# A change to a kernel

A Trainium2 kernel in raw Bass. Each change is traced through the code before it is run; then its result is given, and at the end why.

## The inputs

From the reference program:

~~~python
D_MODEL = 1024
BATCH = 1
SEQ = 512
DEPTH = 1
HEAD_DIM = 64
N_HEADS_A = 8
N_KV_A = 2
N_HEADS_B = 8
N_KV_B = 2
WIDTH_A = N_HEADS_A * HEAD_DIM
WIDTH_B = N_HEADS_B * HEAD_DIM
MIX_WIDTH = WIDTH_A + WIDTH_B
Q_BLOCK = 128
WINDOW = 128
GRID_W = 64
ROPE_THETA = 10000.0
EPS = 1e-6
D_FF = ((8 * D_MODEL + 3 * 256 - 1) // (3 * 256)) * 256
IN_COLS = (N_HEADS_A + 2 * N_KV_A + N_HEADS_B + 2 * N_KV_B) * HEAD_DIM
SPLITS = tuple(int(s) for s in np.cumsum([WIDTH_A, N_KV_A * HEAD_DIM, N_KV_A * HEAD_DIM,
                                           WIDTH_B, N_KV_B * HEAD_DIM])[:])
CHUNK = 64
MIX_WIDTH_2 = D_MODEL
ATTN_WIDTH = MIX_WIDTH_2 // 2
N_HEADS = 8
HEAD_DIM_2 = ATTN_WIDTH // N_HEADS
POOL_WIDTH = MIX_WIDTH_2 - ATTN_WIDTH
POOL_WINDOWS = (2, 4, 8, 16)
N_POOL_GROUPS = len(POOL_WINDOWS)
POOL_GROUP = POOL_WIDTH // N_POOL_GROUPS
IN_WIDTH = 3 * ATTN_WIDTH + N_HEADS + POOL_WIDTH
D_FF_2 = -(-(8 * D_MODEL) // (3 * 256)) * 256
def setup_inputs(seed=0):
    out = dict(first_inputs(seed))
    for name, value in second_inputs(seed + 1).items():
        if name != "x":
            out[name + "_2"] = value
    return out
def setup_inputs(seed=0):
    import zlib
    import numpy as np
    out = dict(_drawn_inputs(seed))
    spreads = {}
    factors = {'sink_b': 8.0}
    for name, (base, spread) in spreads.items():
        noise = np.random.default_rng([zlib.crc32(name.encode()), seed]).standard_normal(out[name].shape)
        drawn = base * np.exp(spread * noise) if base else spread * noise
        out[name] = __import__('jax').numpy.asarray(drawn.astype(out[name].dtype))
    for name, factor in factors.items():
        out[name] = (out[name] * factor).astype(out[name].dtype)
    return out
~~~

## The kernel

This version passes the check below. Parts that the changes do not touch are left out, as marked.

~~~python
from contextlib import ExitStack
import numpy as np
import concourse.bass as bass
from concourse import mybir
ACT = mybir.ActivationFunctionType
ALU = mybir.AluOpType
AX = mybir.AxisListType
F32 = mybir.dt.float32
F32R = mybir.dt.float32r
BF16 = mybir.dt.bfloat16
EPS = 1e-6
NEG = -3.0e38
D = 1024
FF = 2816
NF = FF // 128
BASE = 16640
NRAW = 3
NSPLIT = 4
WCOLS = 1056
G_PRE, G_POST, G_FPRE, G_FPOST, G_N1, G_N2, G_A, G_B, G_PS = 0, 8, 16, 24, 32, 40, 48, 52, 56
# ... lines 21 to 49 left out
        for need, fn, sig, by in self.ops:
# ... lines 51 to 58 left out
def rope_and_masks():
# ... lines 60 to 63 left out
    right = np.where(c <= r, 0.0, NEG).astype(np.float32)
    upper = (r <= c).astype(np.float32)
    count = np.zeros((128, 4, 16), np.float32)
    for g in range(4):
# ... lines 68 to 74 stand in the diff
    f1 = (theta ** (-np.arange(32, dtype=np.float64) / 32)).astype(np.float32)
    row, col = np.floor(t / 64).astype(np.float32), (t % 64).astype(np.float32)
    ax = np.concatenate([row[:, None] * fa[None], col[:, None] * fa[None]], axis=1)
    a1 = t[:, None] * f1[None]
    tabs = []
    for ang in (ax, a1):
        cs, sn = np.cos(ang.astype(np.float64)), np.sin(ang.astype(np.float64))
        for full in (np.concatenate([cs, cs], 1), np.concatenate([-sn, sn], 1)):
            tabs.append(full.astype(np.float32).reshape(4, 128, 64).transpose(1, 0, 2).reshape(128, 256))
    small = np.concatenate([left, right, upper, count.reshape(128, 64), sel], axis=1)
    return ident, np.ascontiguousarray(small), np.ascontiguousarray(np.concatenate(tabs, axis=1))
def program(nc, x_t, gain_cols, w_in, q_norm_a, k_norm_a, sink_b, w_out, w_gate, w_up, w_down, w_in_2, b_forget_2,
# ... lines 87 to 89 left out
    def sg(name):
        if name not in signals:
            signals[name] = Signal(ctx.enter_context(nc.semaphore(name)))
        return signals[name]
    PE, SCA, VEC, POOL, SP = (Queue(n) for n in ("pe", "act", "dve", "pool", "sp"))
# ... lines 95 to 97 left out
    XT = sb("XT", [128, 8, 512], F32, o_xt)
    HH = sb("HH", [128, 8, 512], F32R, o_hh)
    HL = sb("HL", [128, 8, 512], F32R, o_hl)
    o_raw = 49152
    RAW = [sb(f"RAW{i}", [128, WCOLS], F32, o_raw + 4224 * i) for i in range(NRAW)]
    o_w = o_raw + 4224 * NRAW
    WH = [sb(f"WH{i}", [128, WCOLS], F32R, o_w + 8448 * i) for i in range(NSPLIT)]
    WL = [sb(f"WL{i}", [128, WCOLS], F32R, o_w + 8448 * i + 4224) for i in range(NSPLIT)]
# ... lines 106 to 112 left out
    ONES = const("ONES", [128, 128], F32, 512)
    UPPER = const("UPPER", [128, 128], F32, 512)
# ... lines 115 to 119 left out
    ICNT = const("ICNT", [128, 4, 16], F32, 256)
    SEL = const("SEL", [128, 8], F32R, 32)
    SKB = const("SKB", [128, 8], BF16, 16)
    BF = const("BF", [128, 8], F32, 32)
    HALF = const("HALF", [128, 1], F32, 4)
    RN = const("RN", [128, 4], F32, 16)
# ... lines 126 to 129 left out
    DEN = const("DEN", [128, 8], F32, 32)
# ... lines 131 to 133 left out
    SKT = const("SKT", [128, 8], F32, 32)
# ... lines 135 to 137 left out
    def rg(name, shape, dt, off):
        t = sb(name, shape, dt, o_r + off)
        n = 4 if dt != BF16 else 2
        for s in shape[1:]:
            n *= s
        assert off + n <= REG, (name, off + n, REG)
        return t
# ... lines 145 to 147 left out
    OR = rg("OR", [128, 8, 512], F32, 16384)
    QS = rg("QS", [128, 8, 512], F32R, 32768)
# ... lines 150 to 161 left out
    KLN = rg("KLN", [128, 4, 256], F32R, 28672)
    STK = rg("STK", [128, 4, 4, 128], F32R, 102528)
# ... lines 164 to 168 left out
    FFH = rg("FFH", [128, NF, 512], F32R, 8192)
    FFL = rg("FFL", [128, NF, 512], F32R, 8192 + 2048 * NF)
# ... lines 171 to 175 left out
    NSUM2 = rg("NSUM2", [128, 512], F32, o_n + 10240)
    R2 = rg("R2", [128, 512], F32, o_n + 12288)
    MIX2 = sb("MIX2", [128, 8, 512], F32, o_hl)
    QS2 = rg("QS2", [128, 8, 512], F32R, 16384)
    K1B = rg("K1B", [128, 8, 512], F32R, 32768)
    K2B = rg("K2B", [128, 4, 512], F32R, 49152)
    VSB = rg("VSB", [128, 8, 4, 128], F32R, 57344)
# ... lines 183 to 203 stand in the diff
    JNK = rg("JNK", [128, 512], F32, o_n + 4096)
    SSF = rg("SSF", [128, 8], F32, o_n + 6144)
    SSG = rg("SSG", [128, 4], F32, o_n + 6176)
    RFN = rg("RFN", [128, 4], F32, o_n + 6208)
    B = [ctx.enter_context(nc.psum_tensor(f"B{i}", [128, 512], F32)) for i in range(8)]
    bank_free = [[] for _ in range(8)]
    def f32(ap):
        return ap.bitcast(F32)
    chunks = []
    def wchunk(w, k0, nk, c0, nc_):
# ... lines 214 to 218 left out
    for kh in range(2):
        wchunk2(w_in, 4 * kh, 4, 512, 1280)
        wchunk2(w_in, 4 * kh, 4, 640, 1408)
    for c0 in (0, 256, 768, 1024):
        for kh in range(2):
            wchunk(w_in, 4 * kh, 4, c0, 256)
    for kh, mps in ((0, (0, 1, 2)), (1, (0, 1, 2))):
        for mp in mps:
            wchunk(w_out, 4 * kh, 4, 256 * mp, 256)
    for kh in range(2):
        wchunk(w_out, 4 * kh, 4, 768, 256)
    def ffn_chunks(wg, wu, interleave):
        for p in range(NF // 2):
            order = [(w, kh) for kh in range(2) for w in (wg, wu)] if p == 0 and interleave else \
                [(w, kh) for w in (wg, wu) for kh in range(2)]
            for w, kh in order:
                wchunk(w, 4 * kh, 4, 256 * p, 256)
    ffn_chunks(w_gate, w_up, True)
    KD = [(k, min(4, NF - k)) for k in range(0, NF, 4)]
    for mp in range(4):
        for k0, nk in KD:
            wchunk(w_down, k0, nk, 256 * mp, 256)
# ... lines 241 to 247 stand in the diff
    for kh, mps in ((1, (0, 1, 2)), (0, (0, 1, 2))):
        for mp in mps:
            wchunk(w_out_2, 4 * kh, 4, 256 * mp, 256)
    for kh in (1, 0):
        wchunk(w_out_2, 4 * kh, 4, 768, 256)
# ... lines 253 to 256 left out
    class Weights:
# ... lines 258 to 261 left out
        def view(self, t, j):
            _, nk, n = chunks[j]
            return t[:, :nk * n].rearrange("p (k c) -> p k c", k=nk)
        def load(self):
# ... lines 266 to 269 left out
            dst = self.view(RAW[j % NRAW], j)
# ... lines 271 to 276 left out
        def split(self):
# ... lines 278 to 280 left out
            _, nk, n = chunks[j]
            raw, hi, lo = (t[:, :nk * n] for t in (RAW[j % NRAW], WH[j % NSPLIT], WL[j % NSPLIT]))
# ... lines 283 to 294 left out
        def ahead(self, n):
            self.flush()
            while self.loaded < min(n, len(chunks)) and self.load():
                pass
            while self.split_n < min(n, len(chunks)):
                if not self.split():
                    break
                if not self.defer:
                    self.flush()
                self.load()
            while self.load():
                pass
        def take(self, more=2):
            j = self.next
            self.next += 1
            while self.split_n <= j:
                if not self.split():
                    self.flush()
                    if self.split_n <= j and not self.split():
                        assert self.load()
            if j not in self.lo or not more:
                self.flush()
            while self.load():
                pass
            if more:
                self.ahead(j + 1 + more)
            assert self.split_n > j
            return j, self.view(WH[j % NSPLIT], j), self.view(WL[j % NSPLIT], j), [self.hi[j], self.lo[j]]
    W = Weights()
    def mm3(dst, sta, mov, start, stop, *waits, sig=None):
        (sh, sl), (mh, ml) = sta, mov
        PE(lambda e: e.matmul(dst, sh, mh, start=start, stop=False), *waits)
        PE(lambda e: e.matmul(dst, sh, ml, start=False, stop=False))
        return PE(lambda e: e.matmul(dst, sl, mh, start=False, stop=stop), sig=sig)
    def transpose(dst, src, *waits, sig=None):
        n = src.shape[0]
        return PE(lambda e: e.transpose(dst, src, IDENT[0:n, 0:n]), *waits, sig=sig)
# ... lines 332 to 359 left out
    ld_bf = POOL(lambda e: e.dma_start(BF[:, :], b_forget_2[0:1, :].broadcast_to([128, 8])), sig=sg("dma_bf"), by=16)
# ... lines 361 to 363 left out
    def gcol(g, k):
        return GC[:, g + k:g + k + 1]
# ... lines 366 to 369 left out
    def prep(kt):
        hi = SCA(lambda e: e.activation(HH[:, kt, :], XT[:, kt, :], ACT.Copy, scale=gcol(G_PRE, kt)),
# ... lines 372 to 402 left out
        A.consts = VEC(lambda e: e.tensor_copy(SEL[:, :], CSM[:, 448:456]), sig=sg("dve_c"))
# ... lines 404 to 407 left out
        s3 = VEC(lambda e: e.tensor_tensor(SKT[0:1, :], SKT[0:1, :], SKT2[0:1, :], ALU.subtract), s2, s2b,
                 sig=sg("dve_sk"))
        A.sink_ready = VEC(lambda e: e.tensor_copy(SKB[64:65, :], SKT[0:1, :]), s3, sig=sg("dve_sk"))
# ... lines 411 to 424 left out
        A.tables = tk
    class Bag:
        pass
    A = Bag()
# ... lines 429 to 446 left out
    for kt in range(4):
# ... lines 448 to 450 left out
    for kt in range(4, 8):
# ... lines 452 to 454 left out
    def rstd_tokens(sums, n, bank, done):
        nb = sums.shape[1] // 128
        i = rstd_use[0]
        rstd_use[0] += 1
        v, r = RSC[:, i, 0:nb], RSC[:, i, 4:4 + nb]
        for b in range(nb):
            m = PE(lambda e, b=b: e.matmul(B[bank][:, b:b + 1], sums[:, 128 * b:128 * b + 128], ONES[:, 0:1],
                                           start=True, stop=True), done, ones_ready, bank_free[bank],
                   sig=sg("pe_misc") if b == nb - 1 else None)
        a = VEC(lambda e: e.tensor_scalar(v, B[bank][:, 0:nb], 1.0 / n, EPS, ALU.mult, ALU.add), m, sig=sg("dve_row"))
        bank_free[bank] = [a]
        return r, POOL(lambda e: e.tensor_tensor(r, v, half_col([128, nb]), ALU.pow), a, sig=sg("pool_row"))
    def rstd_rows(dst, r, done, bank, dst_free):
        nb = r.shape[1]
        for b in range(nb):
            m = PE(lambda e, b=b: e.matmul(B[bank][:, 128 * b:128 * b + 128], r[:, b:b + 1].to_broadcast([128, 128]),
                                           IDENT[:, :], start=True, stop=True), done, ld_ident, bank_free[bank],
                   sig=sg("pe_misc") if b == nb - 1 else None)
        c = VEC(lambda e: e.tensor_copy(dst, B[bank][:, 0:128 * nb]), m, dst_free, sig=sg("dve_row"))
        bank_free[bank] = [c]
        return c
    def nat_rstd(r, done):
        a = VEC(lambda e: e.tensor_copy(RN[:, :], r), done, sig=sg("dve_rn"))
        return VEC(lambda e: e.tensor_scalar(RN8[:, :], RN[:, :], 0.125, None, ALU.mult), a, sig=sg("dve_rn"))
    r_nat = rstd_tokens(XSUM, D, 5, xs["sum"])
    other_constants()
    kv_mm(7)
    rn = nat_rstd(*r_nat)
    t_ring = [3, 4]
    t_count = [0]
    def t_bank():
        bk = t_ring[t_count[0] % 2]
        t_count[0] += 1
        return bk
    A.q_ready, A.k_ready, A.v_ready = {}, None, None
    A.qraw_free = A.wb_free = A.stk_free = None
    A.qs_free = {}
    def v_evac(banks, vs, r, h0, nh, step, done, waits):
        for bk in sorted({bk for bk, _ in banks}):
            mine = [(b, B[bk][:, off:off + 64 * nh].rearrange("p (h c) -> p h c", c=64))
                    for b, (bank, off) in enumerate(banks) if bank == bk]
            for b, src in mine:
                hi = SCA(lambda e, src=src, b=b: e.activation(vs[:, h0:h0 + nh, b, 0:64], src, ACT.Copy,
                                                              scale=r[:, b:b + 1]), done, waits, sig=sg("act_v"))
            for b, src in mine:
                tok = VEC(lambda e, src=src, b=b: e.scalar_tensor_tensor(
                    vs[:, h0:h0 + nh, b, 64:128], src, r[:, b:b + 1], f32(vs[:, h0:h0 + nh, b, 0:64]),
                    ALU.mult, ALU.subtract), hi, waits, sig=sg("dve_v"))
            bank_free[bk] = [tok]
        return tok
    def rope(kind, banks, done, slot, turn_banks):
        n_a = {"qa": 4, "qb": 0, "k": 2}[kind]
        scale = RN8 if kind == "qb" else RN
        ev = []
# ... lines 509 to 545 left out
        for h0, nh, t1, t2 in parts:
# ... lines 547 to 558 left out
        A.qraw_free = ta
        yield
        rot = VEC(lambda e: e.tensor_tensor(WA[:, :, :], WA[:, :, :], WB[:, :, :], ALU.add), ta, sig=sg("dve_q"))
        A.wb_free = rot
# ... lines 563 to 599 left out
        A.stk_free = tr
# ... lines 601 to 605 left out
    def nat_proj(banks, hs, res):
        for kh in range(2):
            j, wh, wl, wt = W.take()
            n = wh.shape[2]
            for k in range(4):
                kt = 4 * kh + k
                for b in range(4):
                    bk, off = banks[b]
                    tok = slice(128 * b, 128 * b + 128)
                    t = mm3(B[bk][:, off:off + n], (HH[:, kt, tok], HL[:, kt, tok]), (wh[:, k, :], wl[:, k, :]),
                            kt == 0 and off == 0, kt == 7 and (off > 0 or n > 256), hs[kt], wt, bank_free[bk] if kt == 0 else None,
                            sig=sg("pe_proj") if (k == 3 and b == 3) else None)
                    if b % 2:
                        yield
            W.free[j] = t
        res.append(t)
    PJ = [(6, 0), (6, 256), (7, 0), (7, 256)]
    def q_group(kind, slot, turn_banks=(6, 7)):
        res = []
        yield from nat_proj(PJ, h_ready, res)
        yield from rope(kind, PJ, res[0], slot, turn_banks)
    def drain(gen):
        for _ in gen:
            pass
    KB = [(0, 0), (0, 256), (1, 0), (1, 256)]
    VB = [(2, 0), (2, 256), (3, 0), (3, 256)]
    A.v_ready = v_evac(VB, VS, RN, 0, 4, None, kv_done, rn)
    A.wb_free = A.stk_free = [rn, A.consts, A.tables]
# ... lines 634 to 647 left out
    drain(kgen)
    proj4 = q_group("qb", 8)
    proj5 = q_group("qb", 12)
    drain(proj0)
# ... lines 652 to 771 left out
    def filler(gens):
        live = list(gens)
        def go(n):
            while n > 0 and live:
                try:
                    next(live[0])
                    n -= 1
                except StopIteration:
                    live.pop(0)
        return go
# ... lines 782 to 814 left out
        src = OR[:, 4 * g:4 * g + 4, :]
# ... lines 816 to 822 left out
        A.sq4_free = s
# ... lines 824 to 837 left out
        A.rw_free = n
    A.sq4_free = A.rw_free = None
    def late_a():
        A.h_free = (signals["pe_proj"], signals["pe_proj"].value)
        yield from group_norm(0, G_A, 6, A.h_free)
    def spread(plan):
        given = [0] * len(plan)
        def go(i):
            for p, (gen, s0, s1, n) in enumerate(plan):
                if s0 <= i < s1:
                    want = -(-n * (i + 1 - s0) // (s1 - s0))
                    while given[p] < want:
                        given[p] += 1
                        next(gen, None)
                if i == s1 - 1:
                    drain(gen)
        return go
# ... lines 855 to 871 left out
    def tr_mm(dst, chunk, k, m, h, kt, cols, start, stop, *waits, sig=None):
        j, wh, wl, wt = chunk
        hh, hl = h
        return mm3(dst, (wh[:, k, 128 * m:128 * m + 128], wl[:, k, 128 * m:128 * m + 128]),
                   (hh[:, kt, cols], hl[:, kt, cols]), start, stop, wt, *waits, sig=sig)
    ALLC = slice(0, 512)
    HALVES = [slice(0, 256), slice(256, 512)]
    class PostNorm:
# ... lines 880 to 909 left out
        def half(self, hf, bank, done):
            cols = HALVES[hf]
# ... lines 912 to 933 left out
            for kt in range(8):
# ... lines 935 to 938 left out
                xx = VEC(lambda e, kt=kt, n=n: e.tensor_tensor(XT[:, kt, cols], XT[:, kt, cols], NU[n][:, :], ALU.add),
# ... lines 940 to 943 left out
                hi = SCA(lambda e, kt=kt: e.activation(HH[:, kt, cols], XT[:, kt, cols], ACT.Copy,
                                                       scale=gcol(self.gn, kt)), xx, self.h_free[hf], sig=sg("act_h"))
                def lo(kt=kt, hi=hi, xx=xx):
# ... lines 947 to 950 left out
                if kt == 0:
                    sums = SCA(lambda e: e.activation(NSUM2[:, cols], XT[:, 0, cols], ACT.Square), xx, self.work_free,
                               sig=sg("act_xsq"))
                else:
                    z = kt % 2
                    q = SCA(lambda e, kt=kt, z=z: e.activation(NSQ[z][:, 0:256], XT[:, kt, cols], ACT.Square), xx,
                            self.nsq[z], sig=sg("act_xsq"))
                    sums = POOL(lambda e, z=z: e.tensor_tensor(NSUM2[:, cols], NSUM2[:, cols], NSQ[z][:, 0:256], ALU.add),
                                q, sums, sig=sg("pool_xsum"))
                    self.nsq[z] = sums
                self.sums2[hf] = sums
# ... lines 962 to 968 stand in the diff
            for ch, k0, nk in groups:
                for k in range(nk):
                    for m in range(2):
                        t = tr_mm(B[banks[hf]][:, 256 * m:256 * m + 256], ch, k, m, src, k0 + k, HALVES[hf],
                                  fresh and n == 0 and m == 0, n == tot - 1 and m == 1, ready[k0 + k],
                                  bank_free[banks[hf]] if n == 0 and fresh else None,
# ... lines 975 to 981 left out
        drain(tail(0))
        c0 = pn.half(0, banks[0], last[0])
        next(c0)
        for i, _ in enumerate(tail(1)):
# ... lines 986 to 989 left out
        c1 = pn.half(1, banks[1], last[1])
# ... lines 991 to 993 left out
        next(c1)
        for kt in range(8):
            while pn.h[kt][0] is None:
                next(c0)
            if kt == 1:
                pairs[1] = take_next(POOL)
            if kt in (3, 5):
                next(c1)
            mm_next(0, kt, pairs[kt // 4])
# ... lines 1003 to 1009 stand in the diff
        W.lo_queue = VEC
        return r
    OH = (HH, HL)
    mpb = {0: (6, 7), 1: (0, 1), 2: (2, 3)}
    gb = group_norm(1, G_B, 4, A.h_free)
    drain(gb)
    bank_w = {}
    for kh in range(2):
        for mp in range(3):
            ch = W.take()
# ... lines 1020 to 1030 left out
    for mp in range(3):
# ... lines 1032 to 1045 left out
    barrier(post1, [(ch_a, 0, 4), (ch_b, 4, 4)], OH, hs_o, (4, 5), True, take2, ffn_half)
    def glu(fi, n, cols, pg, pu, r, done, free, it):
# ... lines 1048 to 1052 left out
        lv = FFL[:, fi:fi + n, cols] if n > 1 else FFL[:, fi, cols]
# ... lines 1054 to 1058 left out
        hi = SCA(lambda e: e.activation(hv, view(tu), ACT.Copy), f, free, sig=sg("act_ff"))
        lo = VEC(lambda e: e.tensor_tensor(lv, view(tu), f32(hv), ALU.subtract), hi, f, sig=sg("dve_ff"))
# ... lines 1061 to 1063 left out
    def ffn_pair(p, h_tok, bset, between):
        for gu in range(2):
            for kh in range(2):
                ch = W.take()
# ... lines 1068 to 1076 left out
    def ffn(h_tok, sums, first, f_free, sets):
        F.ts_free, F.tu_free = [f_free, f_free], [f_free, f_free]
        f_ready = [None] * NF
# ... lines 1080 to 1087 left out
        for p in range(1, NF // 2):
            bset = sets[p % 2]
            t = ffn_pair(p, h_tok, bset, between1 if p == 1 else lambda i: None)
            for m in range(2):
                a, b_, lo = glu(2 * p + m, 1, ALLC, B[bset[m]], B[bset[2 + m]], R2, [t, st["r2"]], f_free, m)
# ... lines 1093 to 1097 left out
    def first1(f_ready, r2):
        for hf in range(2):
            bg, bu = 2 * hf, 2 * hf + 1
            a, b_, lo = glu(0, 2, HALVES[hf], B[bg], B[bu], R2, [pair0[0], pair0[1], r2], f_free1, hf)
            bank_free[bg], bank_free[bu] = [a], [b_]
            f_ready[0] = f_ready[1] = lo
    f_ready, ff_end, _ = ffn(lambda kt: post1.h[kt], lambda: post1.sums2, first1, f_free1, [(0, 1, 2, 3), (4, 5, 6, 7)])
    FS = (FFH, FFL)
# ... lines 1106 to 1108 left out
    post2 = PostNorm(MIX2, G_FPOST, G_N1, [ff_end], nsum_free, (0, 1), None, True, [ff_end, ff_end])
    dpb = {0: (4, 5), 1: (6, 7), 2: (0, 1)}
    for mp in range(3):
        for k0, nk in KD:
            ch = W.take()
# ... lines 1114 to 1122 left out
    for k0, nk in KD[:3]:
        ch = W.take()
# ... lines 1125 to 1132 left out
        W.free[ch[0]] = t
    tail_ch = [(W.take(2 if i == 0 else 0), k0, nk) for i, (k0, nk) in enumerate(KD[3:])]
    qk_t = {}
    def qk_half(hf, kt, chs):
        for which in range(2):
            j, wh, wl, wt = chs[which]
            bk = (4 + which) if hf == 0 else (6 + which)
            for bb in range(2):
                b = 2 * hf + bb
                tok = slice(128 * b, 128 * b + 128)
                t = mm3(B[bk][:, 256 * bb:256 * bb + 256], (HH[:, kt, tok], HL[:, kt, tok]),
                        (wh[:, kt % 4, :], wl[:, kt % 4, :]), kt == 0 and bb == 0, kt == 7 and bb == 1, wt,
                        post2.h[kt][hf], bank_free[bk] if kt == 0 else None,
                        sig=sg("pe_proj") if (kt % 4 == 3 and bb == 1) else None)
# ... lines 1147 to 1157 stand in the diff
    A2.stk_free = chain_end
    A2.kln_free = chain_end
# ... lines 1160 to 1174 stand in the diff
        st = STK2[:, :, :, :].rearrange("p b (h s) c -> p b h s c", s=2)
        for bk in sorted({bk for bk, _ in banks}):
            mine = [(b, s, B[bk][:, off:off + 256].rearrange("p (h s c) -> p h s c", s=2, c=64)[:, :, s, :])
                    for b, (bank, off) in enumerate(banks) if bank == bk for s in range(2)]
            for b, s, src in mine:
                hi = SCA(lambda e, b=b, s=s, src=src: e.activation(
                    st[:, b, :, s, 64 * s:64 * s + 64], src, ACT.Copy, scale=RN8[:, b:b + 1]),
                    done, rn2, A2.stk_free, sig=sg("act_q"))
            yield
            for b, s, src in mine:
                lo = VEC(lambda e, b=b, s=s, src=src: e.scalar_tensor_tensor(
                    st[:, b, :, s, 64 - 64 * s:128 - 64 * s], src, RN8[:, b:b + 1],
                    f32(st[:, b, :, s, 64 * s:64 * s + 64]), ALU.mult, ALU.subtract), hi, A2.stk_free, rn2,
                    sig=sg("dve_q"))
            bank_free[bk] = [lo]
            yield
        def ready(evs):
            for h in range(4):
# ... lines 1193 to 1211 stand in the diff
        def ready(evs):
            A2.kln_free = A2.stk_free
            for h in range(4):
                A2.k_ready[h0 + h] = evs
# ... lines 1216 to 1250 stand in the diff
    ex = SCA(lambda e: e.activation(FL1[:, :, :], FL1[:, :, :], ACT.Exp, scale=-1.0), t1, sig=sg("act_f"))
    w1 = v(lambda e: e.tensor_scalar(FL2[:, :, :], FL1[:, :, :], 1.0, None, ALU.add), ex)
    ln = SCA(lambda e: e.activation(FL3[:, :, :], FL2[:, :, :], ACT.Ln), w1, sig=sg("act_f"))
    d1 = v(lambda e: e.scalar_tensor_tensor(FL1[:, :, :], FL2[:, :, :], -1.0, FL1[:, :, :], ALU.add, ALU.subtract), w1)
    rc = v(lambda e: e.reciprocal(FL2[:, :, :], FL2[:, :, :]), d1, ln)
# ... lines 1256 to 1280 stand in the diff
        for b in range(4):
            u = Unit()
            u.h, u.b, u.pair = h, b, 2 * h + b // 2
            s = h % 2
            u.kb, u.n = 0, 128 * (b + 1)
            u.width = u.n
            u.q = QS2[:, h, 128 * b:128 * b + 128]
            u.qh = QS2[64 * s:64 * s + 64, h, 128 * b:128 * b + 128]
            u.k1 = K1B[:, h, 0:u.n]
# ... lines 1290 to 1297 stand in the diff
            units2.append(u)
    att2 = Attention(units2, PRB, OTB, VSB)
    mix_ready = [None] * 8
# ... lines 1301 to 1317 stand in the diff
                    kt = 4 * kh + k
                    for m in range(2):
                        bk = 6 + m
                        t = tr_mm(B[bk][:, :], ch, k, m, (HH, HL), kt, ALLC, kt == 0, kt == 7, h2r[kt],
                                  bank_free[bk] if kt == 0 else None, sig=sg("pe_u") if k == 3 else None)
                        yield
# ... lines 1324 to 1416 stand in the diff
        hi = SCA(lambda e: e.activation(HH[:, m, :], XT[:, m, :], ACT.Copy, scale=gcol(G_N2, m)), x3[m], sig=sg("act_h"))
        h3[m] = VEC(lambda e: e.scalar_tensor_tensor(HL[:, m, :], XT[:, m, :], gcol(G_N2, m), f32(HH[:, m, :]),
                                                     ALU.mult, ALU.subtract), hi, x3[m], sig=sg("dve_h"))
        if m == 0:
            s3[0] = SCA(lambda e: e.activation(NSUM2[:, :], XT[:, 0, :], ACT.Square), x3[0], ur_done, sig=sg("act_xsq"))
        else:
            i = m % 2
            q = SCA(lambda e: e.activation(NSQ[i][:, :], XT[:, m, :], ACT.Square), x3[m], nsq_free[i], a_free,
                    sig=sg("act_xsq"))
            s3[0] = POOL(lambda e: e.tensor_tensor(NSUM2[:, :], NSUM2[:, :], NSQ[i][:, :], ALU.add), q, s3[0],
                         sig=sg("pool_xsum"))
# ... lines 1428 to 1442 stand in the diff
        kh, gu = c // 2, c % 2
        for k in range(4):
            kt = 4 * kh + k
            for m in range(2):
                bk = 2 * gu + m
                t = tr_mm(B[bk][:, :], ch, k, m, (HH, HL), kt, ALLC, kt == 0, kt == 7, h3[kt],
                          bank_free[bk] if kt == 0 else None, sig=sg("pe_ff") if (k == 3 and m == 1) else None)
        W.free[ch[0]] = t
    def first2(f_ready, r2):
        for m in range(2):
# ... lines 1453 to 1459 stand in the diff
               sig=sg("dma_fg"), by=16)
    x3n = None
    x3n_t = []
# ... lines 1463 to 1474 left out
    def finish(b, q, bank, done):
        cols = slice(512 * q, 512 * q + 512)
        x4[b, q] = VEC(lambda e: e.tensor_tensor(X3N[:, b, cols], B[bank][:, :], X3N[:, b, cols], ALU.add), done, x3n,
                       sig=sg("dve_x4"))
        bank_free[bank] = [x4[b, q]]
# ... lines 1480 to 1486 left out
    for q in range(2):
        head = nchunk if q == 0 else nchunk - HOLD
        for c in range(head):
            j, wh, wl, wt = W.take()
# ... lines 1491 to 1506 left out
        bk = dsets[1][b]
        for i, (j, wh, wl, wt) in enumerate(hold):
# ... lines 1509 to 1522 left out
        W.free[c[0]] = t
    SP(lambda e: e.wait_ge(signals["dma_out"].handle, 64))
    assert W.next == len(chunks)
    with nc.Block() as block:
        @block.sync
        def _(e):
            SP.play(e)
        @block.scalar
        def _(e):
            SCA.play(e)
        @block.vector
        def _(e):
            VEC.play(e)
        @block.gpsimd
        def _(e):
            POOL.play(e)
        @block.tensor
        def _(e):
# ... lines 1541 to 1545 left out
def kernel(**inputs):
# ... lines 1547 to 1555 left out
    for name, a in laid.items():
        arrays[f"in_{name}_dram"] = a
        args.append(nc.dram_tensor(f"in_{name}_dram", a.shape, mybir.dt.from_np(a.dtype), kind="ExternalInput").ap())
    args.append(nc.dram_tensor("out_0_dram", (1, 512, 1024), F32, kind="ExternalOutput").ap())
# ... lines 1560 to 1562 left out
~~~

## The check

Each version is built for the chip and then run in the instruction-level simulator with its race detector on. The run must end, and the outputs must be finite and agree with the reference within bounds. A version can fail by a data race, a semaphore race, a deadlock, NaN or inf, wrong values, a read of memory that it has not written, or a refusal by the build. The simulator fills memory that was never written with NaN and refuses most reads of bytes that still belong to an earlier tile.

## Change 1, to the kernel above

~~~diff
--- before.py
+++ after.py
@@ -68,7 +68,7 @@
         count[:, g, :] = 1.0 / np.minimum(np.arange(16) + 1, 2 ** (g + 1))
     sel = np.zeros((128, 8), np.float32)
     for h in range(8):
-        sel[h, h] = sel[8 + h, h] = 1.0
+        sel[h, h] = sel[32 + h, h] = 1.0
     t = np.arange(512, dtype=np.float32)
     theta = np.float64(10000.0)
     fa = (theta ** (-np.arange(16, dtype=np.float64) / 16)).astype(np.float32)
@@ -183,21 +183,20 @@
     PRB = [rg(f"PRB{i}", [128, 512], F32, 73728 + 2048 * i) for i in range(4)]
     OTB = [rg(f"OTB{i}", [128, 256], F32, 81920 + 1024 * i) for i in range(2)]
     FLG, FL1, FL2, FL3 = (rg(f"FLG{i}", [128, 4, 8], F32, 81920 + 128 * i) for i in range(4))
-    CN = rg("CN", [128, 4, 16], F32R, 82432)
     ORB = rg("ORB", [128, 4, 512], F32, 83968)
-    CT = rg("CT", [16, 512], F32R, 92160)
+    CT = rg("CT", [40, 512], F32R, 92160)
     STK2 = rg("STK2", [128, 4, 4, 128], F32R, 94208)
+    STK3 = rg("STK3", [128, 4, 4, 128], F32R, 73728)
     KLN2 = rg("KLN2", [128, 4, 256], F32R, 102400)
-    AH = [rg(f"AH{i}", [128, 512], F32R, 94208 + 4096 * i if i < 3 else 73728) for i in range(4)]
-    AL = [rg(f"AL{i}", [128, 512], F32R, 94208 + 4096 * i + 2048 if i < 3 else 75776) for i in range(4)]
-    UR = rg("UR", [128, 4, 512], F32, 16384)
-    _pl = [32768, 36864, 49152, 83968]
+    UR = rg("UR", [128, 4, 512], F32, 94208)
+    _at, _pl = [49152, 102400, 40960, 24576], [32768, 36864, 16384, 20480]
+    AH = [rg(f"AH{i}", [128, 512], F32R, _at[i]) for i in range(4)]
+    AL = [rg(f"AL{i}", [128, 512], F32R, _at[i] + 2048) for i in range(4)]
     PLH = [rg(f"PLH{i}", [128, 512], F32R, _pl[i]) for i in range(4)]
     PLL = [rg(f"PLL{i}", [128, 512], F32R, _pl[i] + 2048) for i in range(4)]
     PS1 = rg("PS1", [128, 512], F32, 57344)
     PS2 = rg("PS2", [128, 512], F32, 59392)
-    PDH = rg("PDH", [128, 512], F32R, 61440)
-    PDL = rg("PDL", [128, 512], F32R, 63488)
+    PD = rg("PD", [128, 512], F32, 61440)
     X3N = sb("X3N", [128, 4, 1024], F32, o_hh)
     YO = sb("YO", [128, 4, 1024], F32, o_hl)
     FG = rg("FG", [128, 1024], F32, o_n)
@@ -241,7 +240,7 @@
     for kh in range(2):
         for c0 in (0, 512):
             wchunk(w_in_2, 4 * kh, 4, c0, 256)
-    for c0, n in ((1024, 256), (1280, 264), (256, 256), (768, 256), (1544, 256), (1800, 256)):
+    for c0, n in ((1280, 264), (1024, 256), (256, 256), (768, 256), (1544, 256), (1800, 256)):
         for kh in range(2):
             wchunk(w_in_2, 4 * kh, 4, c0, n)
     chunks.append(([(w_pool_2[0].rearrange("g p c -> p g c"), 0, 128)], 4, 128))
@@ -962,7 +961,7 @@
                 yield
             pend()
             yield
-    def barrier(pn, groups, src, ready, banks, fresh, take_next, mm_next):
+    def barrier(pn, groups, src, ready, banks, fresh, take_next, mm_next, summed=None):
         last = {}
         def tail(hf):
             tot, n = sum(nk for _, _, nk in groups), 0
@@ -1003,7 +1002,12 @@
         for kt in range(8):
             while pn.h[kt][1] is None:
                 next(c1)
+            if kt == 6 and summed:
+                drain(c1)
+                summed()
             mm_next(1, kt, pairs[kt // 4])
+            if kt % 4 == 3:
+                W.ahead(W.next + 2)
     def take2(queue):
         W.lo_queue = queue
         r = [W.take(0), W.take(0)]
@@ -1147,11 +1151,14 @@
             if hf == 1 and kt % 4 == 3:
                 W.free[j] = t
             qk_t[hf, which] = t
-    barrier(post2, tail_ch, FS, f_ready, (2, 3), False, take2, qk_half)
+    nat2 = {}
+    def nat_rows():
+        r_nat, r_tok = rstd_tokens(NSUM2[:, :], D, 2, post2.sums2)
+        nat2["rn"] = nat_rstd(r_nat, [r_tok, rn])
+        nat2["r2"] = rstd_rows(R2[:, :], r_nat, r_tok, 3, None)
+    barrier(post2, tail_ch, FS, f_ready, (2, 3), False, take2, qk_half, nat_rows)
     f_end = post2.h_free[1]
-    r_nat, r_tok = rstd_tokens(NSUM2[:, :], D, 2, post2.sums2)
-    rn2 = nat_rstd(r_nat, [r_tok, rn])
-    r2 = rstd_rows(R2[:, :], r_nat, r_tok, 3, None)
+    rn2, r2 = nat2["rn"], nat2["r2"]
     chain_end = [r2, (signals["dve_x"], signals["dve_x"].value), (signals["dve_h"], signals["dve_h"].value)]
     A2 = Bag()
     A2.q_ready, A2.k_ready, A2.v_ready = {}, {}, {}
@@ -1160,15 +1167,18 @@
     def stack2(plan, lo, turn_banks, ready):
         evs = []
         for n, (srcs, dst) in enumerate(plan):
-            bk = turn_banks[n % 2]
+            bk = turn_banks[n % 2] if turn_banks else t_bank()
             for h, src in enumerate(srcs):
                 tr = transpose(B[bk][:, 128 * h:128 * h + 128], src, lo, bank_free[bk],
                                sig=sg("pe_tq") if h == len(srcs) - 1 else None)
-            yield
+            if turn_banks:
+                yield
             ev = SCA(lambda e, bk=bk, dst=dst, nh=len(srcs): e.activation(
                 dst, B[bk][:, 0:128 * nh].rearrange("p (h c) -> p h c", h=nh), ACT.Copy), tr, f_end, sig=sg("act_qs"))
             bank_free[bk] = [ev]
             evs.append(ev)
+            if not turn_banks:
+                yield
         A2.stk_free = tr
         ready(evs)
     def q2_evac(banks, done, h0, turn_banks):
@@ -1193,19 +1203,19 @@
                 A2.q_ready[h0 + h] = evs
         yield from stack2([([f32(STK2[:, b, h, :]) for h in range(4)], QS2[:, h0:h0 + 4, 128 * b:128 * b + 128])
                            for b in range(4)], lo, turn_banks, ready)
-    def k2_evac(banks, done, h0, turn_banks):
+    def k2_evac(banks, done, h0, turn_banks, stk, stk_free):
         for bk in sorted({bk for bk, _ in banks}):
             mine = [(b, B[bk][:, off:off + 256].rearrange("p (h c) -> p h c", c=64))
                     for b, (bank, off) in enumerate(banks) if bank == bk]
             for b, src in mine:
                 for s in range(2):
                     hi = SCA(lambda e, b=b, s=s, src=src: e.activation(
-                        STK2[:, b, :, 64 * s:64 * s + 64], src, ACT.Copy, scale=RN[:, b:b + 1]),
-                        done, rn2, A2.stk_free, sig=sg("act_q"))
+                        stk[:, b, :, 64 * s:64 * s + 64], src, ACT.Copy, scale=RN[:, b:b + 1]),
+                        done, rn2, stk_free, sig=sg("act_q"))
             yield
             for b, src in mine:
                 lo = VEC(lambda e, b=b, src=src: e.scalar_tensor_tensor(
-                    KLN2[:, b, :].rearrange("p (h c) -> p h c", c=64), src, RN[:, b:b + 1], f32(STK2[:, b, :, 0:64]),
+                    KLN2[:, b, :].rearrange("p (h c) -> p h c", c=64), src, RN[:, b:b + 1], f32(stk[:, b, :, 0:64]),
                     ALU.mult, ALU.subtract), hi, A2.kln_free, rn2, sig=sg("dve_q"))
             bank_free[bk] = [lo]
             yield
@@ -1216,35 +1226,31 @@
         plan = []
         for b in range(4):
             cols = slice(128 * b, 128 * b + 128)
-            plan.append(([f32(STK2[:, b, h, :]) for h in range(4)], K1B[:, h0:h0 + 4, cols]))
+            plan.append(([f32(stk[:, b, h, :]) for h in range(4)], K1B[:, h0:h0 + 4, cols]))
             plan.append(([f32(KLN2[:, b, 128 * h:128 * h + 128]) for h in range(2)], K2B[:, h0 // 2:h0 // 2 + 2, cols]))
         yield from stack2(plan, lo, turn_banks, ready)
     h2r = post2.h
     QB0 = [(4, 0), (4, 256), (6, 0), (6, 256)]
     KB0 = [(5, 0), (5, 256), (7, 0), (7, 256)]
-    gq = q2_evac(QB0, [qk_t[0, 0], qk_t[1, 0]], 0, (3, 2))
-    gk = k2_evac(KB0, [qk_t[0, 1], qk_t[1, 1]], 0, (3, 2))
-    VA = [(0, 0), (0, 256), (1, 0), (1, 256)]
-    VBK = [(4, 0), (5, 0), (6, 0), (7, 0)]
+    gq = q2_evac(QB0, [qk_t[0, 0], qk_t[1, 0]], 0, (4, 6))
+    gk = k2_evac(KB0, [qk_t[0, 1], qk_t[1, 1]], 0, (4, 6), STK3, f_end)
+    VBK = [(0, 0), (1, 0), (2, 0), (3, 0)]
+    VA = [(5, 0), (5, 256), (7, 0), (7, 256)]
+    for gen in (gq, gk):
+        for _ in range(4):
+            next(gen)
+    both = filler([gq, gk])
     res = []
-    pv_gen = nat_proj(VA, h2r, res)
-    both = filler([gq, gk])
-    for _ in range(4):
-        both(1)
-    for _ in pv_gen:
-        both(2)
-    both(100)
-    A2.v_ready[0] = v_evac(VA, VSB, RN, 0, 4, None, res, [rn2, f_end])
-    res = []
-    drain(nat_proj(VBK, h2r, res))
-    A2.v_ready[1] = v_evac(VBK, VSB, RN, 4, 4, None, res, [rn2, f_end])
+    for i, _ in enumerate(nat_proj(VBK, h2r, res)):
+        if i >= 5:
+            both(1)
     fl = None
     for b in range(4):
         bk = VBK[b][0]
         fl = VEC(lambda e, b=b, bk=bk: e.scalar_tensor_tensor(FLG[:, b, :], B[bk][:, 256:264], RN[:, b:b + 1], BF[:, :],
-                                                             ALU.mult, ALU.add), ld_bf, res, rn2, A2.v_ready[1],
+                                                             ALU.mult, ALU.add), ld_bf, res, rn2, f_end,
                  sig=sg("dve_f"))
-        bank_free[bk] = [fl]
+    ct0 = POOL(lambda e: e.memset(f32(CT[0:32, :]), 0.0), f_end, sig=sg("pool_f"))
     def v(fn, *w):
         return VEC(fn, *w, sig=sg("dve_f"))
     t1 = v(lambda e: e.scalar_tensor_tensor(FL1[:, :, :], FLG[:, :, :], -1.0, FLG[:, :, :], ALU.mult, ALU.max), fl)
@@ -1256,25 +1262,43 @@
     d2 = v(lambda e: e.tensor_tensor(FL1[:, :, :], FL1[:, :, :], FL2[:, :, :], ALU.mult), rc)
     l1 = v(lambda e: e.tensor_tensor(FL3[:, :, :], FL3[:, :, :], FL1[:, :, :], ALU.subtract), d2, ln)
     lf = v(lambda e: e.scalar_tensor_tensor(FLG[:, :, :], FLG[:, :, :], 0.0, FL3[:, :, :], ALU.min, ALU.subtract), l1)
-    for b in range(4):
-        for a in range(b + 1):
-            cs = PE(lambda e, a=a, b=b: e.matmul(B[0][:, 8 * b:8 * b + 8], (UPPER if a == b else ONES)[:, :],
-                                                 FLG[:, a, :], start=a == 0, stop=a == b), lf, A.consts, bank_free[0],
-                    sig=sg("pe_misc") if a == b else None)
-    cps = B[0][:, 0:32].rearrange("p (b h) -> p b h", b=4)
-    ch_ = v(lambda e: e.tensor_scalar(CN[:, :, 0:8], cps, -1.0, None, ALU.mult), cs)
-    cl_ = v(lambda e: e.scalar_tensor_tensor(CN[:, :, 8:16], cps, -1.0, f32(CN[:, :, 0:8]), ALU.mult, ALU.subtract), ch_)
-    for b in range(4):
-        ctt = transpose(B[0][0:16, 128 * b:128 * b + 128], f32(CN[:, b, :]), cl_, sig=sg("pe_misc"))
-    ct = SCA(lambda e: e.activation(CT[:, :], B[0][0:16, :], ACT.Copy), ctt, f_end, sig=sg("act_f"))
-    bank_free[0] = [ct]
+    A2.v_ready[1] = v_evac(VBK, VSB, RN, 4, 4, None, res, [rn2, f_end, fl])
+    def running_sums():
+        for a in range(4):
+            cols = slice(128 * a, 128 * a + 128)
+            cs = PE(lambda e, a=a, cols=cols: e.matmul(B[0][0:8, cols], FLG[:, a, :], UPPER[:, :], start=a == 0,
+                                                       stop=a == 3), lf, A.consts, bank_free[0], sig=sg("pe_misc"))
+            if a < 3:
+                PE(lambda e, a=a: e.matmul(B[0][0:8, 128 * a + 128:512], FLG[:, a, :],
+                                           ONES[:, 0:1].to_broadcast([128, 384 - 128 * a]), start=False, stop=False))
+        ch = VEC(lambda e: e.tensor_scalar(CT[0:8, :], B[0][0:8, :], -1.0, None, ALU.mult), cs, ct0, sig=sg("dve_f"))
+        ct = VEC(lambda e: e.scalar_tensor_tensor(CT[32:40, :], B[0][0:8, :], -1.0, f32(CT[0:8, :]), ALU.mult,
+                                                  ALU.subtract), ch, f_end, sig=sg("dve_f"))
+        bank_free[0] = [ct]
+        return ct
+    res = []
+    for i, _ in enumerate(nat_proj(VA, h2r, res)):
+        both(1)
+        if i == 11:
+            both(100)
+            ct = running_sums()
+    A2.v_ready[0] = v_evac(VA, VSB, RN, 0, 4, None, res, [rn2, f_end])
+    def step(gen):
+        return next(gen, True) is None
     def qk1():
         res = []
         yield from nat_proj(PJ, h2r, res)
-        yield from q2_evac(PJ, res, 4, (6, 7))
-        res = []
-        yield from nat_proj(PJ, h2r, res)
-        yield from k2_evac(PJ, res, 4, (6, 7))
+        q = q2_evac(PJ, res, 4, None)
+        for _ in range(4):
+            next(q)
+            yield
+        res2 = []
+        for i, _ in enumerate(nat_proj(PJ, h2r, res2)):
+            if 3 <= i < 8:
+                step(q)
+            yield
+        k = k2_evac(PJ, res2, 4, None, STK2, A2.stk_free)
+        yield from k
     o2_done = {}
     units2 = []
     for h in range(8):
@@ -1290,8 +1314,8 @@
             u.k2 = K2B[64 * s:64 * s + 64, h // 2, 0:u.n]
             u.ready = lambda h=h: [A2.q_ready[h], A2.k_ready[h], ct]
             u.v, u.v_ready = h, A2.v_ready[h // 4]
-            u.p_free, u.pt_free, u.o_free = [f_end], [f_end], [f_end]
-            u.extra = [(0, u.n, SEL[0:16, h:h + 1].to_broadcast([16, 128]), CT[0:16, 0:u.n], [ct]),
+            u.p_free, u.pt_free, u.o_free = [f_end, A2.stk_free], [f_end], [f_end]
+            u.extra = [(0, u.n, SEL[0:40, h:h + 1].to_broadcast([40, 128]), CT[0:40, 0:u.n], [ct]),
                        (128 * b, 128, IDB[:, :], MRB[:, :], None)]
             u.o = ORB[64 * s:64 * s + 64, h // 2, 256 * (b // 2):256 * (b // 2) + 256]
             u.done = lambda t, h=h: o2_done.setdefault(h, []).append(t)
@@ -1301,17 +1325,31 @@
     def o_split(i):
         src = ORB[:, i, :]
         assert len(o2_done[2 * i]) == len(o2_done[2 * i + 1]) == 2
-        w = [o2_done[2 * i], o2_done[2 * i + 1], A2.stk_free, A2.kln_free]
-        if i == 3:
-            w.append(units2[-1].t)
+        w = [o2_done[2 * i], o2_done[2 * i + 1], A2.kln_free]
         hi = SCA(lambda e: e.activation(AH[i][:, :], src, ACT.Copy), w, sig=sg("act_os"))
         mix_ready[i] = VEC(lambda e: e.tensor_tensor(AL[i][:, :], src, f32(AH[i][:, :]), ALU.subtract), hi, w,
                            sig=sg("dve_os"))
+    mh = [AH[i] for i in range(4)] + [PLH[i] for i in range(4)]
+    ml = [AL[i] for i in range(4)] + [PLL[i] for i in range(4)]
+    mpb2 = {0: (6, 7), 1: (0, 1), 2: (2, 3), 3: (4, 5)}
+    def wo2(mp, kh, first):
+        ch = W.take()
+        j, wh, wl, wt = ch
+        for k in range(4):
+            kt = 4 * kh + k
+            for m in range(2):
+                bk = mpb2[mp][m]
+                t = mm3(B[bk][:, :], (wh[:, k, 128 * m:128 * m + 128], wl[:, k, 128 * m:128 * m + 128]),
+                        (mh[kt][:, :], ml[kt][:, :]), first and k == 0, (not first) and k == 3, wt, mix_ready[kt],
+                        bank_free[bk] if first and k == 0 else None, sig=sg("pe_wo") if k == 3 else None)
+                yield
+        W.free[j] = t
+        wo_tok[mp] = t
+    wo_tok = {}
     def pool_path():
-        ur = []
+        ur = {}
         g0 = units2[15]
-        dead = [g0.s, att2.pv_tok[g0.pair]]
-        for c in range(2):
+        def u_proj(c):
             for kh in range(2):
                 ch = W.take()
                 for k in range(4):
@@ -1324,93 +1362,88 @@
                 W.free[ch[0]] = t
             for m in range(2):
                 g = 2 * c + m
-                ev = VEC(lambda e, g=g, m=m: e.tensor_tensor(UR[:, g, :], B[6 + m][:, :], R2[:, :], ALU.mult), t, r2, dead,
-                         sig=sg("dve_u"))
+                ev = VEC(lambda e, g=g, m=m: e.tensor_tensor(UR[:, g, :], B[6 + m][:, :], R2[:, :], ALU.mult), t, r2,
+                         A2.stk_free, sig=sg("dve_u"))
                 bank_free[6 + m] = [ev]
-                ur.append(ev)
+                ur[g] = ev
                 yield
-        ch = W.take()
-        j, wh, wl, wt = ch
-        ps_free, pd_free = [dead, dead], [dead]
-        for g in range(4):
+        dead = []
+        pool_in = {}
+        state = {"free": None}
+        def levels(g):
             src, last = UR[:, g, :], ur[g]
+            w = [dead, state["free"]]
             cur_t = src
-            n = 0
             for lvl in range(g + 1):
                 sh = 1 << lvl
                 dst = (PS1, PS2)[lvl % 2]
-                cp = VEC(lambda e, dst=dst, cur_t=cur_t, sh=sh: e.tensor_copy(dst[:, 0:sh], cur_t[:, 0:sh]), last,
-                         ps_free, sig=sg("dve_u"))
+                VEC(lambda e, dst=dst, cur_t=cur_t, sh=sh: e.tensor_copy(dst[:, 0:sh], cur_t[:, 0:sh]), last, w,
+                    sig=sg("dve_u"))
                 last = VEC(lambda e, dst=dst, cur_t=cur_t, sh=sh: e.tensor_tensor(
-                    dst[:, sh:512], cur_t[:, sh:512], cur_t[:, 0:512 - sh], ALU.add), last, ps_free, sig=sg("dve_u"))
+                    dst[:, sh:512], cur_t[:, sh:512], cur_t[:, 0:512 - sh], ALU.add), last, w, sig=sg("dve_u"))
                 cur_t = dst[:, :]
                 yield
-            other = (PS1, PS2)[(g + 1) % 2]
-            w = 1 << (g + 1)
-            a = VEC(lambda e, cur_t=cur_t, other=other, g=g: e.tensor_tensor(
-                other[:, 0:16], cur_t[:, 0:16], ICNT[:, g, :], ALU.mult), last, sig=sg("dve_u"))
-            a = VEC(lambda e, other=other, src=src: e.tensor_tensor(other[:, 0:16], other[:, 0:16], src[:, 0:16],
-                                                                   ALU.subtract), a, sig=sg("dve_u"))
-            a2 = VEC(lambda e, cur_t=cur_t, other=other, src=src, w=w: e.scalar_tensor_tensor(
-                other[:, 16:512], cur_t[:, 16:512], 1.0 / w, src[:, 16:512], ALU.mult, ALU.subtract), last, a,
-                sig=sg("dve_u"))
-            yield
-            hi = SCA(lambda e, other=other: e.activation(PDH[:, :], other[:, :], ACT.Copy), a2, pd_free, sig=sg("act_u"))
-            lo = VEC(lambda e, other=other: e.tensor_tensor(PDL[:, :], other[:, :], f32(PDH[:, :]), ALU.subtract), hi,
-                     pd_free, sig=sg("dve_u"))
-            ps_free = [lo]
+            wide = 1 << (g + 1)
+            a = VEC(lambda e: e.tensor_tensor(PD[:, 0:16], cur_t[:, 0:16], ICNT[:, g, :], ALU.mult), last, w,
+                    sig=sg("dve_u"))
+            a = VEC(lambda e: e.tensor_tensor(PD[:, 0:16], PD[:, 0:16], src[:, 0:16], ALU.subtract), a, sig=sg("dve_u"))
+            a = VEC(lambda e: e.scalar_tensor_tensor(PD[:, 16:512], cur_t[:, 16:512], 1.0 / wide, src[:, 16:512],
+                                                     ALU.mult, ALU.subtract), last, a, sig=sg("dve_u"))
+            yield
+            hi = SCA(lambda e: e.activation(PLH[g][:, :], PD[:, :], ACT.Copy), a, dead, sig=sg("act_u"))
+            yield
+            pool_in[g] = state["free"] = VEC(lambda e: e.tensor_tensor(PLL[g][:, :], PD[:, :], f32(PLH[g][:, :]),
+                                                                       ALU.subtract), hi, dead, sig=sg("dve_u"))
+            yield
+        yield from u_proj(0)
+        lv = levels_of(levels, (0, 1))
+        for _ in u_proj(1):
+            if g0.pair in att2.pv_tok:
+                if not dead:
+                    dead += [g0.s, att2.pv_tok[g0.pair]]
+                step(lv)
+            yield
+        yield from lv
+        ch = W.take()
+        j, wh, wl, wt = ch
+        lv = levels_of(levels, (2, 3))
+        def product(g):
             bk = 6 + g % 2
-            yield
-            t = mm3(B[bk][:, :], (wh[:, g, :], wl[:, g, :]), (PDH[:, :], PDL[:, :]), True, True, wt, lo, bank_free[bk],
-                    sig=sg("pe_u"))
-            pd_free = [t]
-            yield
-            pw = [dead] if g < 3 else [mix_ready[0], mix_ready[1]]
-            hi = SCA(lambda e, g=g, bk=bk: e.activation(PLH[g][:, :], B[bk][:, :], ACT.Copy, scale=gcol(G_PS, g)), t, pw,
-                     sig=sg("act_u"))
-            mix_ready[4 + g] = VEC(lambda e, g=g, bk=bk: e.scalar_tensor_tensor(
-                PLL[g][:, :], B[bk][:, :], gcol(G_PS, g), f32(PLH[g][:, :]), ALU.mult, ALU.subtract), hi, pw,
+            t = mm3(B[bk][:, :], (wh[:, g, :], wl[:, g, :]), (PLH[g][:, :], PLL[g][:, :]), True, True, wt, pool_in[g],
+                    bank_free[bk], sig=sg("pe_u"))
+            yield
+            step(lv)
+            hi = SCA(lambda e: e.activation(PLH[g][:, :], B[bk][:, :], ACT.Copy, scale=gcol(G_PS, g)), t, sig=sg("act_u"))
+            yield
+            step(lv)
+            mix_ready[4 + g] = VEC(lambda e: e.scalar_tensor_tensor(
+                PLL[g][:, :], B[bk][:, :], gcol(G_PS, g), f32(PLH[g][:, :]), ALU.mult, ALU.subtract), hi, t,
                 sig=sg("dve_u"))
             bank_free[bk] = [mix_ready[4 + g]]
             yield
-        W.free[j] = t
-    fill_a = filler([qk1()])
-    state = {"b": None}
+            W.free[j] = t
+        for g in range(2):
+            yield from product(g)
+        yield from lv
+        for g in (2, 3):
+            yield from product(g)
+        yield from wo2(0, 1, True)
+    def levels_of(levels, groups):
+        for g in groups:
+            yield from levels(g)
+    plan2 = spread([(qk1(), 0, 14, 53), (pool_path(), 14, 39, 88)])
     def fill2(i):
-        if i < 15:
-            fill_a(4)
-        elif i == 15:
-            fill_a(1000)
         if i == 22:
             o_split(0)
             o_split(1)
-            state["b"] = filler([pool_path()])
         if i == 30:
             o_split(2)
-        if i >= 22:
-            state["b"](5)
+        plan2(i)
     att2.run(fill2)
-    state["b"](1000)
-    o_split(3)
-    mh = [AH[i] for i in range(4)] + [PLH[i] for i in range(4)]
-    ml = [AL[i] for i in range(4)] + [PLL[i] for i in range(4)]
-    mpb2 = {0: (6, 7), 1: (0, 1), 2: (2, 3), 3: (4, 5)}
     h3 = [None] * 8
     x3 = [None] * 8
     s3 = [None]
     nsq_free = [chain_end, chain_end]
-    def wo2(mp, kh, first):
-        ch = W.take()
-        j, wh, wl, wt = ch
-        for k in range(4):
-            kt = 4 * kh + k
-            for m in range(2):
-                bk = mpb2[mp][m]
-                t = mm3(B[bk][:, :], (wh[:, k, 128 * m:128 * m + 128], wl[:, k, 128 * m:128 * m + 128]),
-                        (mh[kt][:, :], ml[kt][:, :]), first and k == 0, (not first) and k == 3, wt, mix_ready[kt],
-                        bank_free[bk] if first and k == 0 else None, sig=sg("pe_wo") if k == 3 else None)
-        W.free[j] = t
-        return t
     def res2(m, bank, done):
         x3[m] = VEC(lambda e: e.tensor_tensor(XT[:, m, :], B[bank][:, :], XT[:, m, :], ALU.add), done, sig=sg("dve_x3"))
         bank_free[bank] = [x3[m]]
@@ -1428,15 +1461,17 @@
             nsq_free[i] = s3[0]
     ur_done = [(signals["dve_u"], signals["dve_u"].value)]
     a_free = []
+    drain(wo2(1, 1, True))
+    o_split(3)
+    drain(wo2(2, 1, True))
     for mp in range(3):
-        wo2(mp, 1, True)
-    done_mp = [wo2(mp, 0, False) for mp in range(3)]
-    wo2(3, 1, True)
-    done_mp.append(wo2(3, 0, False))
-    a_free.append(done_mp[3])
+        drain(wo2(mp, 0, False))
+    drain(wo2(3, 1, True))
+    drain(wo2(3, 0, False))
+    a_free.append(wo_tok[3])
     for mp in range(4):
         for m in range(2):
-            res2(2 * mp + m, mpb2[mp][m], done_mp[mp])
+            res2(2 * mp + m, mpb2[mp][m], wo_tok[mp])
     first_t = []
     chs = [W.take() for _ in range(4)]
     for c, ch in enumerate(chs):
@@ -1453,7 +1488,7 @@
             a, b_, lo = glu(m, 1, ALLC, B[m], B[2 + m], R2, [t, r2], f_free2, m)
             bank_free[m], bank_free[2 + m] = [a], [b_]
             f_ready[m] = lo
-    f_free2 = [done_mp[3], s3[0]]
+    f_free2 = [wo_tok[3], s3[0]]
     f_ready2, ff_end2, _ = ffn(lambda kt: h3[kt], lambda: s3[0], first2, f_free2, [(0, 1, 2, 3), (4, 5, 6, 7)])
     ld_fg = SP(lambda e: e.dma_start(FG[:, :], final_g_2.unsqueeze(0).broadcast_to([128, 1024])),
                [(signals["pe_misc"], signals["pe_misc"].value), (signals["pool_xsum"], signals["pool_xsum"].value)],
~~~

### Trace

1. The diff, hunk by hunk.
- `sel` puts its second one at row 32+h.
- CN goes; CT grows to 40 rows; STK3 is added at 73728; UR moves to 94208; AH/AL/PLH/PLL move; PD replaces PDH/PDL.
- Chunk (1280, 264) precedes (1024, 256).
- `barrier` gains `summed` and `W.ahead(W.next + 2)`.
- `nat_rows` uses banks 2 and 3 inside the barrier.
- `stack2` may use `t_bank()`; `k2_evac` takes `stk, stk_free`.
- V projections use banks 0-3 and 5, 7; the running sums use bank 0, with semaphore pool_f added.
- `qk1`, `u.p_free`, `u.extra`, `o_split`, `wo2`, `pool_path`, `fill2` and the `wo_tok` uses change.

2. CT and SEL. `memset(f32(CT[0:32, :]), 0.0)` covers rows 0-31, `ch` overwrites 0-7 after `ct0`, and `ct` writes 32-39 after `ch`. All 40 contracted rows are therefore written. SEL is 1 at h and 32+h and 0 elsewhere, so the zero rows add nothing. The second VEC op reads partitions 0-7 and writes from partition 32; `SKB[64:65, :]` from `SKT[0:1, :]` already moves quadrants the same way. It has one PSUM input, within the Trainium skill's PSUM limit for VectorE. Both its inputs start at partition 0. The memset on GpSimd touches SBUF only. No unwritten row remains.

3. Running sums. At a=0 a start matmul writes columns 0:128 of bank 0, then `stop=False` ONES adds into 128:512, 384 columns. Do those columns hold old data? The Trainium skill's PSUM page says the first flag clears the written bits of the whole bank, so the first write there overwrites. At a=1 UPPER adds at 128:256 and ONES covers 256:512; at a=2 ONES covers 384:512, 128 columns; a=3 has none. Block b gets the totals of a<b plus its own prefix through `r <= c`. `ch` waits the last `cs`, later on PE than every other matmul. Values agree with the old sums.

4. Weight order. VBK now comes first and reads columns 256:264, so it must receive the 264-wide chunk; it does, 4*264 = 1056 = WCOLS. VA then takes 1024, qk1 takes 256 and 768, and the pool takes 1544, 1800 and w_pool. `wo2` runs (0,1),(1,1),(2,1), then kh 0 for 0-2, then (3,1),(3,0), matching the `w_out_2` chunks.

5. Does `W.free[j] = t` inside `product` release w_pool after group 0? It does record it early. Slot j%4 would be overwritten by chunk j+4. The next take is j+1 in `wo2(0, 1, True)`, after all four products, and `ahead(j + 1 + more)` there splits only through j+3. By the take of j+2 the entry holds group 3's token. No overwrite is emitted early.

6. The barrier. At kt=6, once `drain(c1)` has run, h[6][1], h[7][1] and the second `sums2` are all set; the hf=0 loop has already forced h[7][0]. The lines that set bank_free[2] are left out, but the old call used the same bank after the same generators. `qk_half` uses banks 4-7, so banks 2 and 3 are apart. At kt=3, `ahead` wants two more slots, and `W.free[j] = t` has just freed two for `qk_half`; where a slot is not free, `split` returns false and the loop breaks.

7. The first evacuations. Four `next` calls on gq and on gk pass two banks with two yields each, so banks 4, 6, 5 and 7 are released. `filler` runs gq to its end, then gk, so turn banks 4 and 6 never interleave. gk ends by `both(100)` at i=11. STK3 spans 73728..81920, exactly PRB 0-3; `u.p_free` holds `A2.stk_free`, which is then gk's last transpose, later than STK3's readers. STK3's own write waits `f_end`, as VSB's does over the same dead FF area.

8. Banks 0-3 with the forget gate. VEC reads 256:264 in `fl`, SCA reads the same banks in `v_evac`. Could both meet in one bank? `v_evac(..., [rn2, f_end, fl])` waits the last `fl`. Its VEC half waits `hi`, and bank_free[0] then guards the running sums. The dropped v_ready wait on `fl` is thus replaced by the reverse order. FLG lies under OTB, but scores wait `ct`, which follows the last FLG read.

9. `qk1`. After 16 yields, q takes 4 steps. Steps at i=3..7 give five: four stack items, and the fifth sets `A2.stk_free` and `q_ready`. The argument `A2.stk_free` of the second k2_evac is therefore q's last transpose. Total 16+4+16+12 = 48 yields, below 53, with a drain at i=13, before unit 16. `t_bank()` supplies banks 3 and 4; how attention holds them is left out, but transpose and evacuation are emitted without a yield between and with `bank_free`.

10. Reused memory.
- UR 94208..102400 is STK2; `ev` waits `A2.stk_free` after qk1 is drained.
- PLH/PLL 0,1 are K1B heads 0-3 and PLH/PLL 2,3 are QS2 heads 0-3; `dead` holds unit 15's score token.
- PS1, PS2 and PD are VSB heads 0-2, covered by the PV token of pair 7.
- AH1/AL1 are KLN2, covered by `kln_free`.
- AH2/AL2 are K1B heads 4 and 5, finished with o2_done[4] and [5].
- AH3/AL3 are QS2 heads 4 and 5, earlier than heads 6 and 7.

11. AL0 at 51200 is K2B of heads 2 and 3, yet `o_split(0)` waits only heads 0 and 1. At i=22 `o_split(1)` asserts that heads 2 and 3 have both o2_done tokens emitted, so their normalising steps already stand ahead. ScalarE and VectorE queues are strict FIFO by the Trainium skill; those steps depend on unit 15's scores. The exact engine of each step is in left-out lines, but AL0's VEC write follows `hi` on SCA, so either engine carries the order.

12. Could `dead` still be empty when levels start? `step(lv)` is gated on `g0.pair in att2.pv_tok`. With 88 over 25 steps, u_proj(1) ends near i=24, after i=22 where pair 7 is asserted done. So it is filled.

13. Closures. Ops are stored and played later, so unbound names matter. `cur_t`, `wide`, `src`, `g`, `bk` belong to one generator frame and no longer change; loop lambdas bind defaults. PD's rewrite waits `state["free"]`, the previous PLL, which followed `hi`. PLH's rewrite by the product waits `t`.

14. The end. The pool plan drains at i=38; `run` is left out, but i=22 for unit 15 and i=30 for unit 23 both show a lag of at most 7, and 31+7 = 38. `wo2(0,1)` leaves banks 6, 7 open and nothing later printed touches them before kh 0. `f_free2` uses `wo_tok[3]`, after all AH, PL and UR reads.

15. Weighing: no certain fault stands. The riskiest new access is AL0 over K2B heads 2-3, closed by `mix_ready[i] = VEC(..., hi, w, ...)` behind the emitted unit 15 work. The remaining doubt is in the unseen bank ring and loop length. The forecast is that it passes.

Verdict before the run: it passes the check (chance of passing: 77 in 100).

### Result

The version failed with a data race.

~~~text
PsumBankConflict: PSUM bank conflict (core 0): PE WRITE(B1) and the earlier PE WRITE(B1) both use PSUM bank 1, partitions 0-31, and nothing orders them: the earlier instruction is PE instruction #3905 and engine PE is only synchronized with PE instructions through #3847. PSUM collision: two Tensor Engine matmuls from different row tiles (stationary operands at SBUF partitions 64 and 0, tiling mode 64x128) write the same PSUM bank quadrant (partitions 0-127 and 0-127) without ordering. The PE array runs different row tiles of one tiling mode concurrently; on trn2 this is NRT error 1004 (PSUM_COLLISION) at 4 or more fp32 columns per matmul and silently wrong sums at 1-2 columns.
Prior Instruction I-9892 :  PE Matmult out=[dt.float32@B1_set:[[512, 128], [1, 128]]] in=[dt.float32r@K2B_133_set+131072:[[2048, 64], [1, 128]], dt.float32r@QS2_131_set+262656:[[4096, 64], [1, 128]]] start_tensor_calc=False stop_tensor_calc=False tile_size=(64, 128) tile_position=(64, 0) 
Current Instruction I-9893 :  PE Matmult out=[dt.float32@B1_set:[[512, 128], [1, 128]]] in=[dt.float32r@CT_146_set:[[512, 40], [1, 128]], dt.float32r@SEL_72_set+1:[[8, 40], [0, 128]]] start_tensor_calc=False stop_tensor_calc=False tile_size=(64, 128) tile_position=(0, 0) 
  F
~~~

## Why change 1 failed

Another version passed the same check. Against the failing version (the hunks that bear on the fault; one other is left out):

~~~diff
--- before.py
+++ after.py
@@ -68,7 +68,7 @@
         count[:, g, :] = 1.0 / np.minimum(np.arange(16) + 1, 2 ** (g + 1))
     sel = np.zeros((128, 8), np.float32)
     for h in range(8):
-        sel[h, h] = sel[32 + h, h] = 1.0
+        sel[[h, 32 + h, 64 + h, 96 + h], h] = 1.0
     t = np.arange(512, dtype=np.float32)
     theta = np.float64(10000.0)
     fa = (theta ** (-np.arange(16, dtype=np.float64) / 16)).astype(np.float32)
@@ -184,7 +184,7 @@
     OTB = [rg(f"OTB{i}", [128, 256], F32, 81920 + 1024 * i) for i in range(2)]
     FLG, FL1, FL2, FL3 = (rg(f"FLG{i}", [128, 4, 8], F32, 81920 + 128 * i) for i in range(4))
     ORB = rg("ORB", [128, 4, 512], F32, 83968)
-    CT = rg("CT", [40, 512], F32R, 92160)
+    CT = rg("CT", [104, 512], F32R, 92160)
     STK2 = rg("STK2", [128, 4, 4, 128], F32R, 94208)
     STK3 = rg("STK3", [128, 4, 4, 128], F32R, 73728)
     KLN2 = rg("KLN2", [128, 4, 256], F32R, 102400)
@@ -1250,7 +1250,7 @@
         fl = VEC(lambda e, b=b, bk=bk: e.scalar_tensor_tensor(FLG[:, b, :], B[bk][:, 256:264], RN[:, b:b + 1], BF[:, :],
                                                              ALU.mult, ALU.add), ld_bf, res, rn2, f_end,
                  sig=sg("dve_f"))
-    ct0 = POOL(lambda e: e.memset(f32(CT[0:32, :]), 0.0), f_end, sig=sg("pool_f"))
+    ct0 = POOL(lambda e: e.memset(f32(CT[:, :]), 0.0), f_end, sig=sg("pool_f"))
     def v(fn, *w):
         return VEC(fn, *w, sig=sg("dve_f"))
     t1 = v(lambda e: e.scalar_tensor_tensor(FL1[:, :, :], FLG[:, :, :], -1.0, FLG[:, :, :], ALU.mult, ALU.max), fl)
@@ -1275,7 +1275,8 @@
         ct = VEC(lambda e: e.scalar_tensor_tensor(CT[32:40, :], B[0][0:8, :], -1.0, f32(CT[0:8, :]), ALU.mult,
                                                   ALU.subtract), ch, f_end, sig=sg("dve_f"))
         bank_free[0] = [ct]
-        return ct
+        SCA(lambda e: e.activation(CT[64:72, :], f32(CT[0:8, :]), ACT.Copy), ch, sig=sg("act_f"))
+        return [ct, SCA(lambda e: e.activation(CT[96:104, :], f32(CT[32:40, :]), ACT.Copy), ct, sig=sg("act_f"))]
     res = []
     for i, _ in enumerate(nat_proj(VA, h2r, res)):
         both(1)
@@ -1315,7 +1316,8 @@
             u.ready = lambda h=h: [A2.q_ready[h], A2.k_ready[h], ct]
             u.v, u.v_ready = h, A2.v_ready[h // 4]
             u.p_free, u.pt_free, u.o_free = [f_end, A2.stk_free], [f_end], [f_end]
-            u.extra = [(0, u.n, SEL[0:40, h:h + 1].to_broadcast([40, 128]), CT[0:40, 0:u.n], [ct]),
+            u.extra = [(0, u.n, SEL[64 * s:64 * s + 40, h:h + 1].to_broadcast([40, 128]),
+                        CT[64 * s:64 * s + 40, 0:u.n], [ct]),
                        (128 * b, 128, IDB[:, :], MRB[:, :], None)]
             u.o = ORB[64 * s:64 * s + 64, h // 2, 256 * (b // 2):256 * (b // 2) + 256]
             u.done = lambda t, h=h: o2_done.setdefault(h, []).append(t)
~~~

The rule comes from the message and the Trainium skill's PSUM page: TensorE matmuls from different row tiles of one tiling mode must not write one PSUM bank quadrant unordered.

For odd heads `s = h % 2` is 1, so `u.k2 = K2B[64 * s:64 * s + 64, ...]` contracts partitions 64-127: a 64-row tile at (64, 0). The new `SEL[0:40, h:h + 1]` and `CT[0:40, 0:u.n]` contract 40 rows, which take a 64-row tile at (0, 0). I-9892 (K2B) and I-9893 (CT) follow each other on PE into B1, 128 columns. The offsets agree: 262656 = 64*4096 + 512 and `SEL+1` give head 1, block 0.

In the passing kernel `SEL[0:16...]` and `CT[0:16...]` started at partition 0 too. Sixteen rows fit a 32-row tile, likely another tiling mode, which kept the pair apart; no printed run shows that mode.

The repair starts both operands at `64 * s`, fills `CT[64:72]` and `CT[96:104]`, zeroes the remaining rows and sets matching SEL ones. Both matmuls then share a row tile: a cure. The page measures error 1004 for such writes at four or more columns, and these write 128, so the fault is real on the chip too.

The trace in hindsight. Step 2 went wrong. It checked `SEL[0:40, h:h + 1]` and `CT[0:40, 0:u.n]` for written rows and for values ("the zero rows add nothing"), and closed with "No unwritten row remains". It assumed that a longer contraction changes only the sum, and never asked which row tile 40 rows occupy. No step compared these operands with the neighbouring matmuls of the same accumulation group.

The printed code held the evidence: `u.k2` and `u.qh` start at `64 * s`, and `u.extra` adds its product to the same scores from partition 0. The PSUM page warns about row tiles sharing a bank, and the TensorE page gives the row tile from the start partition.

Step 15 named AL0 over K2B as the riskiest access; that was not what failed. Recounted, the byte offsets of steps 10 and 11 (94208 to 102400, and 51200) and the 48 yields of step 9 hold.

To carry over. When a change alters the contracted row count of a matmul in an accumulation group, work out the row tile size and start partition of each matmul in the group. Two positions in one tiling mode must not write the same PSUM bank quadrant unordered.
